# A change to a kernel

A Trainium2 kernel in Tile. Each change is traced through the code before it is run; then its result is given, and at the end why.

## The inputs

From the reference program:

~~~python
D_MODEL = 1024
BATCH = 1
SEQ = 1024
DEPTH = 1
GRID_W = 64
CTX_LEN = 256
GLA_HEADS = 4
GLA_DK = D_MODEL // 2
GLA_DV = D_MODEL
GLA_HK = GLA_DK // GLA_HEADS
GLA_HV = GLA_DV // GLA_HEADS
GLA_RANK = 16
GLA_GATE_NORM = 16.0
GLA_CHUNK = 64
CONV_CH = D_MODEL
CONV_K = 3
N_EXPERTS = 16
EC_CAPACITY = 2
D_EXPERT = 2 * D_MODEL
N_MOD = 6
EPS = 1e-6
P_IN = 2 * GLA_DK + 2 * GLA_DV + 2 * GLA_RANK + 3 * CONV_CH + 2 * D_MODEL
kernel_name = "hybrid_gla_shortconv_ecmoe_dit"
_drawn_inputs = setup_inputs
def setup_inputs(seed: int = 0) -> dict:
    key = jax.random.key(seed)
    ks = jax.random.split(key, 21)
    D = D_MODEL
    def nrm(k, shape, s):
        return jax.random.normal(k, shape, jnp.float32) * s
    return {
        "x": nrm(ks[0], (BATCH, SEQ, D), 1.0),
        "c": nrm(ks[1], (BATCH, D), 1.0),
        "ctx": nrm(ks[2], (BATCH, CTX_LEN, D), 1.0),
        "c_ctx": nrm(ks[3], (D,), 1.0),
        "w_ada": nrm(ks[4], (DEPTH, D, N_MOD * D), 0.5 * D ** -0.5),
        "b_ada": nrm(ks[5], (DEPTH, N_MOD * D), 0.01),
        "norm1_g": 1.0 + nrm(ks[6], (DEPTH, D), 0.05),
        "norm2_g": 1.0 + nrm(ks[7], (DEPTH, D), 0.05),
        "w_in": nrm(ks[8], (DEPTH, D, P_IN), D ** -0.5),
        "gla_w_a_up": nrm(ks[9], (DEPTH, 2, GLA_RANK, GLA_DK), GLA_RANK ** -0.5),
        "gla_b_a": nrm(ks[10], (DEPTH, 2, GLA_DK), 0.1),
        "gla_norm_g": 1.0 + nrm(ks[11], (DEPTH, GLA_HV), 0.05),
        "gla_w_o": nrm(ks[12], (DEPTH, GLA_DV, D), GLA_DV ** -0.5),
        "conv_w": nrm(ks[13], (DEPTH, CONV_K, CONV_CH), CONV_K ** -0.5),
        "conv_w_out": nrm(ks[14], (DEPTH, CONV_CH, D), CONV_CH ** -0.5),
        "merge_w_out": nrm(ks[15], (DEPTH, D, D), D ** -0.5),
        "router_w": nrm(ks[16], (DEPTH, D, N_EXPERTS), D ** -0.5),
        "exp_w_gate": nrm(ks[17], (DEPTH, N_EXPERTS, D, D_EXPERT), D ** -0.5),
        "exp_w_up": nrm(ks[18], (DEPTH, N_EXPERTS, D, D_EXPERT), D ** -0.5),
        "exp_w_down": nrm(ks[19], (DEPTH, N_EXPERTS, D_EXPERT, D), D_EXPERT ** -0.5),
        "final_g": 1.0 + nrm(ks[20], (D,), 0.05),
    }
def setup_inputs(seed=0):
    import zlib
    import numpy as np
    out = dict(_drawn_inputs(seed))
    spreads = {}
    factors = {'ctx': 5.584,
     'c_ctx': 8.0,
     'b_ada': 5.036,
     'norm2_g': 4.853,
     'gla_w_a_up': 2.853,
     'gla_b_a': 8.0,
     'gla_norm_g': 8.0}
    for name, (base, spread) in spreads.items():
        noise = np.random.default_rng([zlib.crc32(name.encode()), seed]).standard_normal(out[name].shape)
        drawn = base * np.exp(spread * noise) if base else spread * noise
        out[name] = __import__('jax').numpy.asarray(drawn.astype(out[name].dtype))
    for name, factor in factors.items():
        out[name] = (out[name] * factor).astype(out[name].dtype)
    return out
~~~

## The kernel

This version passes the check below. Parts that the changes do not touch are left out, as marked.

~~~python
from contextlib import ExitStack
import concourse.bass as bass
import concourse.tile as tile
from concourse import mybir
from concourse.masks import make_identity
from concourse._compat import with_exitstack
F32 = mybir.dt.float32
F32R = mybir.dt.float32r
I32 = mybir.dt.int32
U32 = mybir.dt.uint32
U8 = mybir.dt.uint8
BF16 = mybir.dt.bfloat16
AF = mybir.ActivationFunctionType
OP = mybir.AluOpType
AX = mybir.AxisListType
D = 1024
N = 1024
NCTX = 256
KT = 8
H = 4
DK = 128
DV = 256
C = 128
NCH = N // C
NE = 16
CAP = 128
DE = 2048
EPS = 1e-6
O_Q, O_K, O_V, O_G, O_LR, O_U, O_BG, O_CG, O_RG, O_RC = 0, 512, 1024, 2048, 3072, 3104, 4128, 5152, 6176, 7200
@with_exitstack
def block_kernel(ctx: ExitStack, tc, x, c, cx, c_ctx, w_ada, b_ada, norm1_g, norm2_g, w_in, w_a_up, b_a,
# ... lines 32 to 34 left out
    V, S, G, T = nc.vector, nc.scalar, nc.gpsimd, nc.tensor
# ... lines 36 to 39 left out
    def open_pool(name, side="left", bufs=1):
        cm = tc.tile_pool(name=name, bufs=bufs, side=side, reuse_waits="tile")
        return cm, cm.__enter__()
    def close(cm):
        cm.__exit__(None, None, None)
    dram = ctx.enter_context(tc.tile_pool(name="dram", bufs=1, space=bass.MemoryType.DRAM))
    psum = ctx.enter_context(tc.tile_pool(name="psum", bufs=8, space=bass.MemoryType.PSUM))
    const = ctx.enter_context(tc.tile_pool(name="const", bufs=1))
    small = ctx.enter_context(tc.tile_pool(name="small", bufs=2))
    xpool = ctx.enter_context(tc.tile_pool(name="xp", bufs=8))
    wp, wts = open_pool("wts")
    def X(name, dt=F32R):
        return xpool.tile([128, 2048], dt, name=name, tag="X", bufs=8)
    def ps(name="ps"):
        return psum.tile([128, 512], F32, name=name, tag="ps")
    def split(hi, lo, src):
        S.copy(hi, src)
        V.tensor_sub(lo, src, hi.bitcast(F32))
    def mm3(p, a, b, first, last):
        T.matmul(p, a[0], b[0], start=first, stop=False)
        T.matmul(p, a[0], b[1], start=False, stop=False)
        T.matmul(p, a[1], b[0], start=False, stop=last)
    def drain(gen, n=None):
        i = 0
        while n is None or i < n:
            try:
                next(gen)
            except StopIteration:
                return True
            i += 1
        return False
    class Stream:
        def __init__(self, units, load, halve, ahead_load, ahead_split):
            self.u, self.load, self.halve = units, load, halve
            self.al, self.asp = ahead_load, ahead_split
            self.nl = self.ns = self.nu = 0
            self.raw, self.out = {}, {}
        def fill(self, n=None):
            while self.nl < min(len(self.u), self.ns + (n or (self.al(self.ns) if callable(self.al) else self.al))):
                self.raw[self.nl] = self.load(self.u[self.nl])
                self.nl += 1
        def get(self, ahead=None):
            i = self.nu
            self.nu += 1
            want = min(len(self.u), i + 1 + (self.asp if ahead is None else ahead))
            while self.ns < want:
                self.fill()
                self.out[self.ns] = self.halve(self.u[self.ns], self.raw.pop(self.ns))
                self.ns += 1
                self.fill()
            return self.out.pop(i)
    WRAW, WHL = 3, 3
    def w_load(u):
        src, nk, cols, scale = u
        raw = wts.tile([128, 1024], F32, name="wraw", tag="wraw", bufs=WRAW)
        nc.sync.dma_start(raw.rearrange("p (k c) -> p k c", k=nk), src.rearrange("(k p) c -> p k c", p=128))
        return raw
    def w_halve(u, raw):
        src, nk, cols, scale = u
# ... lines 99 to 101 left out
        hi = wts.tile([128, 1024], F32R, name="whi", tag="whi", bufs=WHL)
        lo = wts.tile([128, 1024], F32R, name="wlo", tag="wlo", bufs=WHL)
# ... lines 104 to 115 left out
    units = []
    def uz(src, scale=None):
        units.append((src, 8, 128, scale))
    def um(src):
        units.append((src[0:512], 4, 256, None))
        units.append((src[512:1024], 4, 256, None))
# ... lines 122 to 143 left out
    def get_m():
        a, b = ws.get(2), ws.get(2)
        return lambda k: (a if k < 4 else b)(k % 4)
    mhalf = const.tile([128, 8], F32, name="mhalf")
    V.memset(mhalf, -0.5)
    def rstd_of(dst, ssq, n, cols, eng=None):
        a = small.tile([128, cols], F32, name="rs_a", tag="rs_a", bufs=4)
        r = small.tile([128, cols], F32, name="rs_r", tag="rs_r", bufs=4)
        t = small.tile([128, cols], F32, name="rs_t", tag="rs_t", bufs=4)
        eng = eng or V
        eng.tensor_scalar(a, ssq, 1.0 / n, EPS, op0=OP.mult, op1=OP.add)
        G.tensor_tensor(r, a, mhalf[:, :cols], op=OP.pow)
        eng.tensor_mul(t, r, r)
        eng.tensor_mul(t, t, a)
        eng.tensor_scalar(t, t, -0.5, 1.5, op0=OP.mult, op1=OP.add)
        eng.tensor_mul(dst, r, t)
    ident = const.tile([128, 128], F32, name="ident")
    make_identity(nc, ident)
    ones = const.tile([128, 128], F32, name="ones")
    V.memset(ones, 1.0)
    jm = small.tile([128, 2, 128], I32, name="jm", bufs=1)
    G.iota(jm, pattern=[[0, 2], [1, 128]], base=0, channel_multiplier=-1)
    maskf = const.tile([128, 256], U8, name="maskf")
    maskb = const.tile([128, 256], U8, name="maskb")
    V.tensor_scalar(maskf, jm.rearrange("p a b -> p (a b)"), 0, None, op0=OP.is_ge)
    V.tensor_scalar(maskb, jm.rearrange("p a b -> p (a b)"), 0, None, op0=OP.is_le)
    vrow = small.tile([128, 128], F32, name="vrow", bufs=1)
    V.memset(vrow, 0.0)
    r0 = 0
    VO = {}
# ... lines 174 to 186 left out
    vec = const.tile([128, 128], F32, name="vec")
    V.tensor_copy(vec, vps[:, :128])
    def vcol(nm, i=0, n=1):
        return vec[:, VO[nm] + i:VO[nm] + i + n]
    cS = const.tile([128, 2, KT], F32, name="cS")
    sg_ = small.tile([128, 2 * KT], F32, name="sg_")
    S.activation(sg_, vec[:, 0:16], AF.Exp, scale=-1.0)
    V.tensor_scalar(sg_, sg_, 1.0, None, op0=OP.add)
# ... lines 195 to 199 left out
    GB = 15
    def g4(name, dt=F32):
        return gw.tile([128, N], dt, name=name, tag="g4", bufs=GB)
    def g2(name, dt=F32):
        return gw.tile([128, 512], dt, name=name, tag="g2", bufs=4)
    q4 = g4
    def load_into(xt, src, t):
        nc.sync.dma_start(xt, src[t * 128:(t + 1) * 128, :])
        return xt
    def load_rows(src, t0, n):
        return [load_into(q4("xt"), src, t0 + t) for t in range(n)]
    def norm_rows(xs):
        for xt in xs:
            sq = gw.tile([128, D], BF16, name="sq", tag="g2", bufs=4)
            ssq = small.tile([128, 1], F32, name="ssq_h", tag="ssq_h")
            S.activation(sq, xt, AF.Square, accum_out=ssq)
            rs = small.tile([128, 1], F32, name="rs_h", tag="rs_h")
            rstd_of(rs, ssq, D, 1)
            V.tensor_scalar(xt, xt, rs, None, op0=OP.mult)
    def transposed(xs, k, p, o):
        for t, xt in enumerate(xs):
            T.transpose(p[:, o + t * 128:o + (t + 1) * 128], xt[:, k * 128:(k + 1) * 128], ident)
    def modulated(p, k, cond, hi, lo):
        w = hi.shape[1]
        y = g2("yt")
        g, b = G1[:, k, cond:cond + 1], mod[:, k, cond:cond + 1]
        if k % 2:
            V.tensor_scalar(y[:, :w], p, g, b, op0=OP.mult, op1=OP.add)
        else:
            S.activation(y[:, :w], p, AF.Identity, bias=b, scale=g)
        split(hi, lo, y[:, :w])
    xc = load_rows(cx, 0, 2)
    pairs = []
    def load_pair():
        j = len(pairs)
        t = X("adaw", F32)
        t3 = t.rearrange("p (k c) -> p k c", k=8)
        for b in range(2):
            nc.sync.dma_start(t3[:, :, b * 128:(b + 1) * 128],
                              w_ada[:, b * D + j * 128:b * D + (j + 1) * 128].rearrange("(k p) c -> p k c", p=128))
        pairs.append(t3)
    load_pair()
    lrraw = hpool.tile([128, KT, 32], F32, name="lrraw")
# ... lines 243 to 251 left out
    smask = gpool.tile([128, N + 1], BF16, name="smask")
    G.memset(smask, 1.0)
    G.memset(smask[:, 0:N + 1:C], 0.0)
    AFZ = [gpool.tile([128, 256], F32, name=f"az{d}") for d in range(2)]
    for d in range(2):
        G.memset(AFZ[d], 0.0)
    mod = const.tile([128, 16, 2], F32, name="mod")
    G1 = const.tile([128, KT, 2], F32, name="G1")
    cS32 = hpool.tile([128, KT, 32], F32, name="cS32")
    G.memset(cS32, 0.0)
    V.tensor_copy(cS32[:, :, 0:2], cS.rearrange("p a k -> p k a"))
    def ada_mm(j):
        p = ps()
        for k in range(KT):
            q = 32 * (k % 4)
            T.matmul(p[q:q + 32, :256], cS32[:, k], pairs[j][:, k], start=(k < 4), stop=(k >= 4))
        a = hpool.tile([128, 256], F32, name="ada", tag="ada", bufs=2)
        V.tensor_copy(a, p[:, :256])
        return a
    def ada_cols(j, a):
        p = ps()
        for b in range(2):
            T.transpose(p[:, b * 128:(b + 1) * 128], a[:, b * 128:(b + 1) * 128], ident)
        t = small.tile([128, 2, 2], F32, name="adat", tag="adat")
        V.tensor_reduce(t, p[:, :256].rearrange("p (b q c) -> p b c q", b=2, q=4)[:, :, 0:2, :], axis=AX.X, op=OP.add)
        V.tensor_tensor(mod[:, j:16:8, :], t, vec[:, VO["b_ada"] + j:VO["b_ada"] + 16:8, None].to_broadcast([128, 2, 2]),
                        op=OP.add)
        V.tensor_scalar(G1[:, j, :], mod[:, 8 + j, :], 1.0, vcol("g1", j), op0=OP.add, op1=OP.mult)
    def split_lr():
        for t, eng in ((lrh, 0), (lrl, 1)):
            t4 = t.rearrange("p (k a c) -> p k a c", k=8, a=4)
            if eng == 0:
                for k in range(KT):
                    S.copy(t4[:, k], lrraw[:, k, None, :].to_broadcast([128, 4, 32]))
            else:
                h4 = lrh.rearrange("p (k a c) -> p k a c", k=8, a=4)
                for k in range(KT):
                    V.tensor_tensor(t4[:, k], lrraw[:, k, None, :].to_broadcast([128, 4, 32]), h4[:, k].bitcast(F32),
                                    op=OP.subtract)
    hcX = [(q4("hch", F32R), q4("hcl", F32R)) for g in range(2)]
    hcT = [tuple(a[:, (k % 4) * 256:(k % 4 + 1) * 256] for a in hcX[k // 4]) for k in range(KT)]
    def ctx_in(k):
        p = ps()
        transposed(xc, k, p, 0)
        modulated(p[:, :NCTX], k, 1, *hcT[k])
# ... lines 297 to 302 left out
    wa = gpool.tile([96, 2, 512], F32R, name="wa")
# ... lines 304 to 311 left out
    for j in range(KT):
# ... lines 313 to 331 left out
        if j + 1 < KT:
            ctx_in(j + 1)
    def lr_out(p, w, dst):
        S.copy(dst[0:32], p[0:32, :w])
        S.copy(dst[64:96], p[64:96, :w])
        th = g2("lr_t", F32R)
        S.copy(th[32:64, :w], p[32:64, :w])
        V.tensor_sub(dst[32:64], p[32:64, :w], th[32:64, :w].bitcast(F32))
    def low_rank(src, w, dst):
        p = ps()
        for k in range(KT):
            mm3(p[:, :w], (lrh[:, k * 128:(k + 1) * 128], lrl[:, k * 128:(k + 1) * 128]), src(k), k == 0, k == KT - 1)
        lr_out(p, w, dst)
    def decay_mm(lr, d, h, p):
        T.matmul(p, wa[:, d, h * 128:(h + 1) * 128], lr, start=True, stop=True)
    def decay_in(a, m, p, d, h):
        bcol = vcol("b_a", 4 * d + h)
        S.activation(a, p, AF.Abs, bias=bcol)
        V.tensor_scalar(m, p, bcol, 0.0, op0=OP.add, op1=OP.min)
    def after(e):
        o1 = small.tile([128, 1], F32, name="o1", tag="o1")
        V.tensor_scalar(o1, e[:, 0:1], 0.0, 1.0, op0=OP.mult, op1=OP.add)
        return o1
    def scan(out, m, mk, d):
        if d == 0:
            V.tensor_tensor_scan(out, mk, m, 0.0, op0=OP.mult, op1=OP.add)
        else:
            V.tensor_tensor_scan(out[:, ::-1], mk[:, ::-1], m[:, ::-1], 0.0, op0=OP.mult, op1=OP.add)
    lrc = hpool.tile([96, NCTX], F32R, name="lrc")
    SCX = gpool.tile([128, 2, H, DV], F32, name="SCX")
# ... lines 362 to 364 left out
    def ctx_decay():
# ... lines 366 to 387 left out
        for d in range(2):
            last = NCTX - 1 if d == 0 else 0
            bl = small.tile([128, H], F32, name="bl", tag="bl")
# ... lines 391 to 399 left out
    def value_out(t, vc):
        for hf in range(2):
            (S.copy if hf else V.tensor_copy)(vc[:, hf * 512:(hf + 1) * 512], pv[t][hf])
        return vc
# ... lines 404 to 408 left out
    def hs(k, a, b):
        o = (k % 2) * 1024
        return hX[k // 2][0][:, o + a:o + b], hX[k // 2][1][:, o + a:o + b]
    def latent_half(xs, f):
        for k in range(KT):
            p = ps()
            transposed(xs, k, p, 0)
            modulated(p, k, 0, *hs(k, f * 512, (f + 1) * 512))
            yield
# ... lines 418 to 446 left out
    lrx = gpool.tile([96, N], F32R, name="lrx")
# ... lines 448 to 453 left out
    def tokens(p, w, t2):
        for b in range(2):
            t = 2 * t2 + b
            for k in range(KT):
                mm3(p[:, b * 256:(b + 1) * 256], hs(k, t * 128, (t + 1) * 128), w(k), k == 0, k == KT - 1)
    def value_block(wv, vt, t2):
        p = ps()
        tokens(p, wv, t2)
        S.copy(vt[t2 // 2][:, (t2 % 2) * 512:(t2 % 2 + 1) * 512], p)
# ... lines 463 to 471 left out
    og_d = dram.tile([8, 128, N], F32, name="og_d")
    sig_d = dram.tile([2, 8, 128, N], F32, name="sig_d")
    MID, LAST = (C // 2 - 1, C // 2), (C - 1, 0)
    def head_decay(h, E, RC, S0):
# ... lines 476 to 487 left out
        for d in range(2):
# ... lines 489 to 495 left out
            r = small.tile([128, NCH + 1], F32, name="rc", tag=f"rc{d}")
# ... lines 497 to 514 left out
    def head_start(h, RC, S0):
        for d in range(2):
            r = RC[d]
            s0 = gw.tile([128, DV], F32, name="s0", tag="sf" if d == 0 else "s0b", bufs=4 if d == 0 else 1)
            V.tensor_scalar(s0, SCX[:, d, h, :], r[:, NCH:], None, op0=OP.mult)
            S0.append(s0)
    def head_core(h, E, RC, S0, vtile, o, ssq):
        qin, kin = [E[0][0], E[1][0]], [E[0][1], E[1][1]]
        def decay_keys(d):
            kd = g4("kd")
            c0 = 0 if d == 0 else 1
            kd3, ki3 = kd.rearrange("p (c s) -> p c s", s=C), kin[d].rearrange("p (c s) -> p c s", s=C)
            V.tensor_tensor(kd3[:, c0:c0 + NCH - 1], ki3[:, c0:c0 + NCH - 1],
                            RC[d][:, c0:c0 + NCH - 1, None].to_broadcast([128, NCH - 1, C]), op=OP.mult)
            return kd
        def to_tokens(kd, kt, lo_, hi_):
            p = ps()
            for c_ in range(lo_, hi_):
                T.transpose(p[:, (c_ % 4) * 128:(c_ % 4 + 1) * 128], kd[:, c_ * 128:(c_ + 1) * 128], ident)
            S.copy(kt[:, lo_ * 128:hi_ * 128], p[:, (lo_ % 4) * 128:(lo_ % 4 + hi_ - lo_) * 128])
        def outer(kt, c_, p):
            T.matmul(p, kt[:, c_ * 128:(c_ + 1) * 128], vtile(c_), start=True, stop=True)
        def update(d, c_, p, s_in, s_out):
            V.scalar_tensor_tensor(s_out, s_in, RC[d][:, c_:c_ + 1], p, op0=OP.mult, op1=OP.add)
# ... lines 539 to 546 left out
        SB = [sb_[c_ // 4][:, (c_ % 4) * 256:(c_ % 4 + 1) * 256] for c_ in range(NCH - 1)] + [S0[1]]
# ... lines 548 to 559 left out
        SF = [S0[0]]
        def scores(j2):
            pa = ps()
            for d in range(2):
                for j in range(2):
                    c_ = 2 * j2 + j
                    T.matmul(pa[:, (2 * d + j) * 128:(2 * d + j + 1) * 128], kin[d][:, c_ * 128:(c_ + 1) * 128],
                             qin[d][:, c_ * 128:(c_ + 1) * 128], start=True, stop=True)
            for d in range(2):
                V.copy_predicated(AFZ[d], maskf if d == 0 else maskb, pa[:, d * 256:(d + 1) * 256])
            A = gw.tile([128, 256], F32, name="A", tag="A", bufs=2)
            V.tensor_add(A, AFZ[0], AFZ[1])
            return A
        def forward(j2):
            p = ps()
            cs = [c_ for c_ in (2 * j2, 2 * j2 + 1) if c_ < NCH - 1]
            for i, c_ in enumerate(cs):
                outer(ktf, c_, p[:, i * 256:(i + 1) * 256])
            for i, c_ in enumerate(cs):
                sn = gw.tile([128, DV], F32, name="sf", tag="sf", bufs=4)
                update(0, c_, p[:, i * 256:(i + 1) * 256], SF[c_], sn)
                SF.append(sn)
        A = scores(0)
        yield
        forward(0)
        for j2 in range(4):
# ... lines 586 to 596 left out
            for j in range(2):
                sq = gw.tile([128, DV], BF16, name="sqo", tag="sqo", bufs=1)
# ... lines 599 to 601 left out
            A = An
        yield
    def gate_block(which, j, f, w):
        p = ps()
        for k in range(KT):
            mm3(p, w(k), hs(k, f * 512, (f + 1) * 512), k == 0, k == KT - 1)
            if k == 3:
                yield
        sgm = g2("sgm")
        S.activation(sgm, p, AF.Sigmoid)
        nc.gpsimd.dma_start(sig_d[which, j, :, f * 512:(f + 1) * 512], sgm)
        yield
    def gates(h):
        for j in range(4):
            w = ws.get()
            for f in range(2):
                yield from gate_block(0 if h < 2 else 1, 4 * (h % 2) + j, f, w)
    def og_store(h, o, f):
        for j in range(2):
            p = ps()
            for t in range(4):
                T.transpose(p[:, t * 128:(t + 1) * 128], o[f][:, t * 256 + j * 128:t * 256 + (j + 1) * 128], ident)
            st = g2("ogs")
            S.copy(st, p)
            nc.gpsimd.dma_start(og_d[2 * h + j, :, f * 512:(f + 1) * 512], st)
    late = []
    for h in range(H):
# ... lines 629 to 661 left out
        ssq = small.tile([128, NCH], F32, name="ssq_o", tag="ssq_o")
# ... lines 663 to 668 left out
        rs = small.tile([128, NCH], F32, name="rs_o", tag="rs_o")
# ... lines 670 to 683 left out
        late.append(lambda h=h, o=o: og_store(h, o, 1))
# ... lines 685 to 689 left out
    def Y(name):
        return ypool.tile([128, 2048], F32R, name=name, tag="Y", bufs=8)
    def t2_(name):
        return cpool.tile([128, 512], F32, name=name, tag="t2", bufs=11)
    mod_d = dram.tile([4, D], F32, name="mod_d")
    onr = cpool.tile([128, 2], F32R, name="onr")
    V.tensor_copy(onr, ones[:, 0:2])
    def later_modulation():
        for i in range(8):
            acc = t2_("acc")
            c0 = 2 * D + i * 512
            for kk in range(4):
                raw = cpool.tile([128, 2, 512], F32, name="raw2", tag="raw2", bufs=1)
# ... lines 703 to 710 left out
            brow = cpool.tile([1, 512], F32, name="brow", tag="brow", bufs=1)
            nc.gpsimd.dma_start(brow, b_ada[:, c0:c0 + 512])
            ph = cpool.tile([128, 2, 512], F32, name="raw2", tag="raw2", bufs=1)
# ... lines 714 to 720 left out
    def cv(k, f):
        return cvT[k // 4][f][0][:, (k % 4) * 512:(k % 4 + 1) * 512], cvT[k // 4][f][1][:, (k % 4) * 512:(k % 4 + 1) * 512]
# ... lines 723 to 750 left out
    P_d = dram.tile([8, 128, N], F32, name="P_d")
    ogX = [[None, None], [None, None]]
    def og_load():
        for f in range(2):
            for g in range(2):
                hi, lo = X("ogh"), X("ogl")
                ogX[g][f] = (hi, lo)
                for k in range(4):
                    t = t2_("ogl")
                    nc.gpsimd.dma_start(t, og_d[4 * g + k, :, f * 512:(f + 1) * 512])
                    split(hi[:, k * 512:(k + 1) * 512], lo[:, k * 512:(k + 1) * 512], t)
                    yield
    def og(k, f):
        return ogX[k // 4][f][0][:, (k % 4) * 512:(k % 4 + 1) * 512], ogX[k // 4][f][1][:, (k % 4) * 512:(k % 4 + 1) * 512]
# ... lines 765 to 777 left out
    gt1 = cpool.tile([128, D], F32, name="gt1", tag="raw2", bufs=1)
    mgF = [[(Y("mgh"), Y("mgl")) for g in range(2)] for f in range(2)]
    mgX = [[mgF[f][g] for f in range(2)] for g in range(2)]
    def mg(k, t):
        f, o_ = t // 4, (k % 4) * 512 + (t % 4) * 128
        return mgX[k // 4][f][0][:, o_:o_ + 128], mgX[k // 4][f][1][:, o_:o_ + 128]
    MW = {}
    def merge_weights(nb):
        for kk in range(2):
            hi, lo = X("mwh"), X("mwl")
            MW[nb, kk] = (hi, lo)
            for q in range(2):
                raw = wts.tile([128, 2, 512], F32, name="wraw", tag="wraw", bufs=WRAW)
                r_ = kk * 512 + q * 256
                nc.sync.dma_start(raw, merge_w_out[r_:r_ + 256, nb * 512:(nb + 1) * 512].rearrange("(k p) c -> p k c", p=128))
                V.tensor_tensor(raw, raw, gt1[:, None, nb * 512:(nb + 1) * 512].to_broadcast([128, 2, 512]), op=OP.mult)
                split(hi[:, q * 1024:(q + 1) * 1024], lo[:, q * 1024:(q + 1) * 1024], raw.rearrange("p a b -> p (a b)"))
                yield
    for f in range(2):
# ... lines 797 to 799 left out
        for j in range(8):
            w = ws.get()
            sgm, pt = t2_("sgl"), t2_("pt")
            nc.gpsimd.dma_start(sgm, sig_d[0, j, :, f * 512:(f + 1) * 512])
            nc.gpsimd.dma_start(pt, P_d[j, :, f * 512:(f + 1) * 512])
            p = ps()
            for k in range(KT):
# ... lines 807 to 810 left out
            split(hi[:, (j % 4) * 512:(j % 4 + 1) * 512], lo[:, (j % 4) * 512:(j % 4 + 1) * 512], sgm)
            if f == 1 and j >= 3:
                drain(mw0, 1)
    mw1 = merge_weights(1)
    drain(mw1)
    close(cp)
    close(wp)
    ER1 = 3
    RING = ER1 + 8
    er1, er1p = open_pool("er1")
    eunits = []
    for e in range(NE):
        for nb in range(4):
            for src in (w_gate, w_up):
                for kk in range(2):
                    eunits.append(src[e, kk * 512:(kk + 1) * 512, nb * 512:(nb + 1) * 512])
        for n2 in range(2):
            for kk in range(4):
                eunits.append(w_down[e, kk * 512:(kk + 1) * 512, n2 * 512:(n2 + 1) * 512])
    cnt = [0]
    def ring():
        i = cnt[0]
        cnt[0] += 1
        if i % RING < ER1:
            return er1p.tile([128, 2048], F32, name="eraw", tag="eraw", bufs=ER1)
        return ypool.tile([128, 2048], F32, name="eraw2", tag="Y", bufs=8)
    xs = []
    TAIL = 4
    def e_load(src, raw=None):
        t = es.nl - len(eunits) + TAIL
        if 0 <= t < 4:
            xt = ring()
            nc.sync.dma_start(xt.rearrange("p (a c) -> p a c", a=2),
                              x1_d[t * 256:(t + 1) * 256, :].rearrange("(a p) c -> p a c", p=128))
            xs.extend([xt[:, :D], xt[:, D:]])
        if raw is None:
            raw = ring()
        nc.sync.dma_start(raw.rearrange("p (k c) -> p k c", k=4), src.rearrange("(k p) c -> p k c", p=128))
        return raw
    def e_halve(u, raw):
        hi, lo = X("ewh"), X("ewl")
        if es.ns < 4:
            S.activation(hi, raw, AF.Copy, scale=one_t)
            for q in range(4):
                q = slice(q * 512, (q + 1) * 512)
                if es.ns < 2:
                    G.tensor_sub(lo[:, q], raw[:, q], hi[:, q].bitcast(F32))
                else:
                    V.scalar_tensor_tensor(lo[:, q], raw[:, q], one_g, hi[:, q].bitcast(F32), op0=OP.mult, op1=OP.subtract)
        elif es.ns >= len(eunits) - 8:
            for q in range(4):
                q = slice(q * 512, (q + 1) * 512)
                split(hi[:, q], lo[:, q], raw[:, q])
        else:
            split(hi, lo, raw)
        return lambda k: (hi[:, k * 512:(k + 1) * 512], lo[:, k * 512:(k + 1) * 512])
    es = Stream(eunits, e_load, e_halve, lambda ns: RING + max(0, min(len(SIDE), SIDE[-1] + 1 - ns)), 2)
    SIDE = (4, 5)
    def side():
        return sp.tile([128, 2048], F32, name="side", tag="side", bufs=2)
    def e_first(*idx):
        for i in idx:
            es.raw[i] = e_load(eunits[i], side() if i in SIDE else None)
    rpc, rp = open_pool("rp", "right")
    spc, sp = open_pool("sp", "right")
    mp, mpool = open_pool("mp", "right")
    jr = mpool.tile([128, 128], I32, name="jr", tag="sq2", bufs=1)
    G.iota(jr, pattern=[[1, 128]], base=0, channel_multiplier=-1)
    oneb = rp.tile([128, 128], BF16, name="oneb")
    V.memset(oneb, 1.0)
    trib = rp.tile([128, 128], BF16, name="trib")
    V.tensor_scalar(trib, jr, 0, -1.0, op0=OP.is_le, op1=OP.mult)
    seg = rp.tile([128, 256], BF16, name="seg")
    V.memset(seg, 1.0)
    V.memset(seg[:, 0:256:8], 0.0)
    iot = mpool.tile([128, 128], I32, name="iot", tag="sq2", bufs=1)
    G.iota(iot, pattern=[[1, 128]], base=1, channel_multiplier=0)
    slots = rp.tile([128, 128], F32, name="slots")
    V.tensor_copy(slots, iot)
    pay = rp.tile([128, NE, 8, 5], BF16, name="pay")
    iop = mpool.tile([128, 2, NE, 8], I32, name="iop", tag="sq2", bufs=1)
# ... lines 892 to 895 left out
    x1_d = dram.tile([N, D], F32, name="x1_d")
    h2_d = dram.tile([N, D], F32, name="h2_d")
    mrow = mpool.tile([24, 128], F32, name="mrow", tag="x1T", bufs=1)
    nc.gpsimd.dma_start(mrow[0:16], mod_d[1:3, :].rearrange("a (r q) -> (a r) q", q=128))
    nc.gpsimd.dma_start(mrow[16:24], final_g.rearrange("(r q) -> r q", q=128))
    wr = rp.tile([128, KT, NE], F32, name="wr")
    nc.gpsimd.dma_start(wr, router_w.rearrange("(k p) e -> p k e", p=128))
    xh = [None] * 8
    def x_load(*ts):
        a = ts[0] * 128
        if len(ts) == 2:
            t2 = side().rearrange("p (a c) -> p a c", a=2)
            nc.sync.dma_start(t2, x[a:a + 256, :].rearrange("(a p) c -> p a c", p=128))
            xh[ts[0]], xh[ts[1]] = t2[:, 0], t2[:, 1]
        else:
            xh[ts[0]] = mpool.tile([128, D], F32, name="x1", tag="x1", bufs=1)
            nc.sync.dma_start(xh[ts[0]], x[a:a + 128, :])
    x_load(0, 1)
    x_load(2, 3)
    wr2 = rp.tile([128, KT, 32], F32, name="wr2")
    G.memset(wr2, 0.0)
    br = rp.tile([128, NE], F32, name="br")
    AF_ = rp.tile([128, NE, 8], F32, name="aff")
    GROUPS = ((0, 1, 2, 3), (4, 5), (6,), (7,))
    afp = [mpool.tile([128, 32 * len(g)], F32, name=f"afp{i}") for i, g in enumerate(GROUPS)]
    for a in afp:
        G.memset(a, 0.0)
    mc = rp.tile([128, 24], F32, name="mc")
    g2c = rp.tile([128, KT], F32, name="g2c")
    def router_weights():
        p = ps()
        T.transpose(p[:, :24], mrow, ident[:24, :24])
        V.tensor_copy(mc, p[:, :24])
        V.scalar_tensor_tensor(g2c, mc[:, 8:16], 1.0, vcol("g2", 0, 8), op0=OP.add, op1=OP.mult)
        V.tensor_tensor(wr2[:, :, :NE], wr, g2c[:, :, None].to_broadcast([128, KT, NE]), op=OP.mult)
        shb = mpool.tile([128, KT, 128], F32, name="shb", tag="h2", bufs=2)
        V.tensor_copy(shb, mc[:, 0:8, None].to_broadcast([128, KT, 128]))
        yield
        p = ps()
        for k in range(KT):
            T.matmul(p[:, :NE], shb[:, k], wr[:, k], start=(k == 0), stop=(k == KT - 1))
        V.tensor_copy(br, p[:, :NE])
        yield
    done = set()
    def finish_tile(t, xt):
        nc.gpsimd.dma_start(x1_d[t * 128:(t + 1) * 128, :], xt)
        sq = mpool.tile([128, D], BF16, name="sq2", tag="sq2", bufs=1)
        ssq = small.tile([128, 1], F32, name="ssq2", tag="ssq2")
        S.activation(sq, xt, AF.Square, accum_out=ssq)
        rs = small.tile([128, 1], F32, name="rs2", tag="rs2", bufs=4)
        rstd_of(rs, ssq, D, 1)
        h2 = mpool.tile([128, D], F32, name="h2", tag="h2", bufs=2)
        S.activation(h2, xt, AF.Copy, scale=rs)
        nc.gpsimd.dma_start(h2_d[t * 128:(t + 1) * 128, :], h2)
        yield
        xT = mpool.tile([128, D], F32, name="x1T", tag="x1T", bufs=1)
        for g in range(2):
            pt = ps()
            for k in range(4):
                kk = 4 * g + k
                T.transpose(pt[:, k * 128:(k + 1) * 128], xt[:, kk * 128:(kk + 1) * 128], ident)
            (S.copy if g or t < 7 else V.tensor_copy)(xT[:, g * 512:(g + 1) * 512], pt)
        yield
        pl = ps()
        for k in range(KT):
            q = 32 * (k % 4)
            T.matmul(pl[q:q + 32, :128], wr2[:, k], xT[:, k * 128:(k + 1) * 128], start=(k < 4), stop=(k >= 4))
        la = mpool.tile([128, 128], F32, name="la", tag="la", bufs=2)
        S.copy(la, pl[:, :128])
        yield
        pl = ps()
        T.transpose(pl[:, :128], la, ident)
        lg = small.tile([128, NE], F32, name="lg", tag="lg")
        V.tensor_reduce(lg, pl[:, :128].rearrange("p (g c) -> p c g", g=4)[:, :NE], axis=AX.X, op=OP.add)
        V.scalar_tensor_tensor(lg, lg, rs, br, op0=OP.mult, op1=OP.add)
        mx = small.tile([128, 1], F32, name="mx", tag="mx")
        V.tensor_reduce(mx, lg, axis=AX.X, op=OP.max, negate=True)
        sm = small.tile([128, 1], F32, name="sm", tag="sm")
        S.activation(lg, lg, AF.Exp, bias=mx, accum_out=sm)
# ... lines 975 to 978 left out
        V.tensor_scalar(af, lg, sm, None, op0=OP.mult)
# ... lines 980 to 984 left out
    def cleaned(v, h, tag, end=None):
        n, w = v.shape
        while h:
            o = mpool.tile([n, w], F32, name="bt", tag=(tag if h > 1 else end) or tag, bufs=2)
            vv, oo = (a.rearrange("p (n two h) -> p n two h", two=2, h=h) for a in (v, o))
            V.tensor_tensor(oo[:, :, 0], vv[:, :, 0], vv[:, :, 1], op=OP.max)
            V.tensor_tensor(oo[:, :, 1], vv[:, :, 0], vv[:, :, 1], op=OP.min)
            v, h = o, h // 2
            yield
        return v
    def merged(a, b, tag, end=None):
        n, w = a.shape
        m = min(2 * w, CAP)
        o = mpool.tile([n, m], F32, name="bt", tag=tag, bufs=2)
        V.tensor_tensor(o[:, :w], a, b[:, ::-1], op=OP.max)
        if m > w:
            V.tensor_tensor(o[:, w:], a, b[:, ::-1], op=OP.min)
        yield
        return (yield from cleaned(o, w // 2, tag, end))
    def group_sorted(i):
        w = afp[i].shape[1]
        a = mpool.tile([128, w], F32, name="sa", tag="sa", bufs=1)
        V.transpose(a, afp[i])
        v = mpool.tile([128, w], F32, name="sv", tag="sv", bufs=1)
# ... lines 1009 to 1014 left out
        for n in (64, 32):
            b = mpool.tile([n, v.shape[1]], F32, name="sb", tag="sb", bufs=1)
# ... lines 1017 to 1021 left out
    def sorter_groups():
        for i, g in enumerate(GROUPS):
            while not set(g) <= done:
                yield
            su[i] = yield from group_sorted(i)
    def sorter_all():
        for i in range(1, len(GROUPS) - 1):
            while i not in su:
                yield
            su["all"] = yield from merged(su["all"] if "all" in su else su[0], su[i], "s")
    one_t = rp.tile([128, 1], F32, name="one_t")
    sg_, sa_ = sorter_groups(), sorter_all()
    rw = router_weights()
    pend = []
    def step(n=7):
        for g in pend[:]:
            if drain(g, 1):
                pend.remove(g)
        for _ in range(n):
            drain(sg_, 1)
            drain(sa_, 1)
    def merge_half(t, nb):
        p = ps()
        for k in range(KT):
            hi, lo = MW[nb, k // 4]
            q = slice((k % 4) * 512, (k % 4 + 1) * 512)
            mm3(p, mg(k, t), (hi[:, q], lo[:, q]), k == 0, k == KT - 1)
            if k == 3:
                step()
        xx = xh[t][:, nb * 512:(nb + 1) * 512]
        V.tensor_tensor(xx, p, xx, op=OP.add)
        if nb == 1:
            pend.append(finish_tile(t, xh[t]))
        step()
    for t in range(4):
        merge_half(t, 0)
    x_load(4)
    e_first(0, 1, 2)
    for t in range(4):
        merge_half(t, 1)
        if t < 2:
            drain(rw, 1)
    x_load(5, 6)
    x_load(7)
    e_first(3, 4, 6, 7, 8)
    for t in range(4, 8):
        merge_half(t, 0)
        merge_half(t, 1)
    while pend:
        step(4)
    while not drain(sg_, 1):
        drain(sa_, 1)
    drain(sa_)
    tmin = mpool.tile([NE, CAP], F32, name="tmin", tag="x1T", bufs=1)
    V.tensor_tensor(tmin, su["all"][:NE], su[len(GROUPS) - 1][:NE, ::-1], op=OP.max)
    tcol = mpool.tile([NE, 1], F32, name="tcol")
    V.tensor_reduce(tcol, tmin, axis=AX.X, op=OP.min)
    V.tensor_copy(tmin, tcol[:, 0:1].to_broadcast([NE, CAP]))
    tp = ps()
    T.transpose(tp[:, :NE], tmin, ident[:NE, :NE])
    sel = mpool.tile([128, 2, NE, 8], BF16, name="sel")
    cum = mpool.tile([128, 2, NE, 8], BF16, name="cum")
# ... lines 1084 to 1087 left out
    V.tensor_tensor_scan(cum.rearrange(flat), seg, sel.rearrange(flat), 0.0, op0=OP.mult, op1=OP.add)
    pp = ps()
    T.matmul(pp[:, :256], trib, sel.rearrange(flat), start=True, stop=False)
    T.matmul(pp[:, :256], oneb, cum.rearrange(flat), start=False, stop=False)
    T.matmul(pp[:, 128:256], oneb, cum[:, 0, :, 7:8].to_broadcast([128, NE, 8]), start=False, stop=True)
    slot = rp.tile([128, NE, 8], F32, name="slot")
    sl2 = mpool.tile([128, 128], F32, name="sl2", tag="sq2", bufs=1)
# ... lines 1095 to 1102 left out
    V.tensor_copy(pay[:, :, :, 4], AF_)
    close(mp)
    e_first(9, 10, 11, 12, 5)
    es.nl = 13
    es.fill()
    epc, ep = open_pool("ep", "right")
    def gather(e):
        oh = ep.tile([128, 8, CAP], BF16, name="oh", tag="oh", bufs=1)
        V.tensor_tensor(oh, slots[:, None, :].to_broadcast([128, 8, CAP]), slot[:, e, :, None].to_broadcast([128, 8, CAP]),
                        op=OP.is_equal)
        p = ps()
        for t in range(8):
            T.matmul(p[:, :5], oh[:, t], pay[:, e, t], start=(t == 0), stop=(t == 7))
        ig = small.tile([128, 2], F32, name="ig", tag="ig", bufs=3)
        V.tensor_reduce(ig[:, 0:1], p[:, 0:2], axis=AX.X, op=OP.add)
        V.tensor_reduce(ig[:, 1:2], p[:, 2:5], axis=AX.X, op=OP.add)
        idc = small.tile([128, 1], U32, name="idc", tag="idc", bufs=3)
        V.tensor_copy(idc, ig[:, 0:1])
        xe = ep.tile([128, D], F32, name="xe", tag="xe", bufs=1)
        nc.gpsimd.indirect_dma_start(out=xe, out_offset=None, in_=h2_d[:, :],
                                     in_offset=bass.IndirectOffsetOnAxis(ap=idc[:, :1], axis=0))
        return idc, xe, ig[:, 1:2], ig[:, 0:1]
    def expert_in(xe):
        hi = ep.tile([128, D], F32R, name="xeh", tag="xeh", bufs=1)
        lo = ep.tile([128, D], F32R, name="xel", tag="xel", bufs=1)
        for g in range(2):
            pt = ps()
            for k in range(4):
                kk = 4 * g + k
                T.transpose(pt[:, k * 128:(k + 1) * 128], xe[:, kk * 128:(kk + 1) * 128], ident)
            y = ep.tile([128, 512], F32, name="xey", tag="sge", bufs=2)
            for k in range(4):
                q = slice(k * 128, (k + 1) * 128)
                S.activation(y[:, q], pt[:, q], AF.Identity, bias=mc[:, 4 * g + k:4 * g + k + 1],
                             scale=g2c[:, 4 * g + k:4 * g + k + 1])
            split(hi[:, g * 512:(g + 1) * 512], lo[:, g * 512:(g + 1) * 512], y)
        return lambda k: (hi[:, k * 128:(k + 1) * 128], lo[:, k * 128:(k + 1) * 128])
    nxt = gather(0)
    one_g = rp.tile([128, 1], F32, name="one_g")
    V.tensor_scalar(one_g, nxt[3], 0.0, 1.0, op0=OP.mult, op1=OP.add)
    gt2 = ep.tile([128, D], F32, name="gt2")
    xe_ = expert_in(nxt[1])
    for e in range(NE):
# ... lines 1146 to 1151 left out
        def hidden_T(nb, sg):
            if nb == 0:
                hdX.extend(sp.tile([128, 2048], F32R, name=f"hd{i}", tag="side", bufs=2) for i in range(2))
            hi, lo = (a[:, nb * 512:(nb + 1) * 512] for a in hdX)
            pt = ps()
            for k in range(4):
                T.transpose(pt[:, k * 128:(k + 1) * 128], sg[:, k * 128:(k + 1) * 128], ident)
            split(hi, lo, pt)
            hd[nb] = (hi, lo)
        prev = None
        for nb in range(4):
            pg, pu = ps(), ps()
            for p in (pg, pu):
                for kk in range(2):
                    w = es.get()
                    for k in range(4):
                        K = 4 * kk + k
                        mm3(p, xT(K), w(k), K == 0, K == KT - 1)
                if p is pg and prev is not None:
                    hidden_T(*prev)
            sg = ep.tile([128, 512], F32, name="sge", tag="sge", bufs=2)
            S.activation(sg, pg, AF.Silu)
            V.tensor_tensor(sg, pu, sg, op=OP.mult)
            if e == 0 and nb == 0:
                nc.gpsimd.dma_start(gt2, mod_d[3:4, :].to_broadcast([128, D]))
            prev = (nb, sg)
        ye = ep.tile([128, D], F32, name="ye", tag="ye", bufs=1)
        if e == NE - 1:
            it = ep.tile([128, N], I32, name="it", tag="xe", bufs=1)
            G.iota(it, pattern=[[1, N]], base=0, channel_multiplier=0)
            oT = ep.tile([128, N], F32R, name="oT", tag="xel", bufs=1)
            V.tensor_scalar(oT, it, nxt[3], None, op0=OP.is_equal)
            fg = ep.tile([128, D], F32, name="fg", tag="xeh", bufs=1)
            def spread(n):
                p = ps()
                for k in range(4):
                    dg = ep.tile([128, 128], F32, name="dg", tag="oh", bufs=1)
                    S.activation(dg, ident, AF.Copy, scale=mc[:, 16 + 4 * n + k:17 + 4 * n + k])
                    T.matmul(p[:, k * 128:(k + 1) * 128], ones, dg, start=True, stop=True)
                S.copy(fg[:, n * 512:(n + 1) * 512], p)
            ssq = small.tile([128, 8, 2], F32, name="ssq3", bufs=1)
            yeX = X("yeX")
            def add_last(t, n):
                p = ps()
                st = oT[:, t * 128:(t + 1) * 128]
                if n == 0:
                    T.matmul(p, st, yeX[:, 0:512], start=True, stop=False)
                    T.matmul(p, st, yeX[:, 512:1024], start=False, stop=True)
                else:
                    T.matmul(p, st.bitcast(F32), ye[:, 512:1024], start=True, stop=True)
                xx = xs[t][:, n * 512:(n + 1) * 512]
                V.tensor_tensor(xx, p, xx, op=OP.add)
                sq = ep.tile([128, 512], F32, name="sq4", tag="sge", bufs=2)
                S.activation(sq, xx, AF.Square, accum_out=ssq[:, t, n:n + 1])
        for n2 in range(2):
            p = ps()
            for kk in range(4):
                w = es.get()
                if n2 == 0 and kk == 2:
                    hidden_T(*prev)
                if n2 == 0 and kk < 2 and e == NE - 1:
                    spread(kk)
                for k in range(4):
                    K = 4 * kk + k
                    q = slice(k * 128, (k + 1) * 128)
                    mm3(p, (hd[kk][0][:, q], hd[kk][1][:, q]), w(k), K == 0, K == 15)
                if e == NE - 1 and n2 == 1 and kk < 3:
                    for t in range(3 * kk, min(8, 3 * kk + 3)):
                        add_last(t, 0)
            if n2 == 0 and e + 1 < NE:
                xe_ = expert_in(nxt[1])
            V.scalar_tensor_tensor(ye[:, n2 * 512:(n2 + 1) * 512], p, gate,
                                   gt2[:, n2 * 512:(n2 + 1) * 512], op0=OP.mult, op1=OP.mult)
            if e == NE - 1 and n2 == 0:
                split(yeX[:, 0:512], yeX[:, 512:1024], ye[:, 0:512])
        if e < NE - 1:
            nc.gpsimd.indirect_dma_start(out=x1_d[:, :], out_offset=bass.IndirectOffsetOnAxis(ap=idc[:, :1], axis=0),
                                         in_=ye, in_offset=None, compute_op=OP.add)
    def last_rows(g):
        n = len(g)
        rs = small.tile([128, 3], F32, name="rs3", tag="rs3", bufs=4)
        sq = small.tile([128, 3], F32, name="sq3", tag="sq3", bufs=4)
        G.tensor_add(sq[:, :n], ssq[:, g[0]:g[0] + n, 0], ssq[:, g[0]:g[0] + n, 1])
        rstd_of(rs[:, :n], sq[:, :n], D, n, G)
        for i, t in enumerate(g):
            V.scalar_tensor_tensor(xs[t], xs[t], rs[:, i:i + 1], fg, op0=OP.mult, op1=OP.mult)
            nc.sync.dma_start(out[t * 128:(t + 1) * 128, :], xs[t])
    groups = ((0,), (1, 2), (3, 4), (5, 6, 7))
# ... lines 1240 to 1244 left out
    last_rows(groups[-1])
    close(epc)
    close(spc)
    close(rpc)
    close(yp)
    close(er1)
_INS = ["x", "c", "ctx", "c_ctx", "w_ada", "b_ada", "norm1_g", "norm2_g", "w_in", "gla_w_a_up", "gla_b_a",
        "gla_norm_g", "gla_w_o", "conv_w", "conv_w_out", "merge_w_out", "router_w",
        "exp_w_gate", "exp_w_up", "exp_w_down", "final_g"]
def kernel(**inputs):
    import numpy as _np
# ... lines 1256 to 1259 left out
    for name in _INS:
        a = _np.ascontiguousarray(inputs[name])
        arrays[f"in_{name}_dram"] = a
        args.append(nc.dram_tensor(f"in_{name}_dram", a.shape, mybir.dt.from_np(a.dtype), kind="ExternalInput").ap())
    o = nc.dram_tensor("out_0_dram", (1, N, D), F32, kind="ExternalOutput").ap()
# ... lines 1265 to 1269 left out
~~~

## The check

Each version is built for the chip and then run in the instruction-level simulator with its race detector on. The run must end, and the outputs must be finite and agree with the reference within bounds. A version can fail by a data race, a semaphore race, a deadlock, NaN or inf, wrong values, a read of memory that it has not written, or a refusal by the build. The simulator fills memory that was never written with NaN and refuses most reads of bytes that still belong to an earlier tile. Tile gives a tile its slot at its first write; tiles of one tag take their slots in the order in which the code first writes them, while other ready work may be reordered; a deadlock over slots is found when the kernel is built.

## Change 1, to the kernel above

~~~diff
--- before.py
+++ after.py
@@ -48,8 +48,11 @@
     small = ctx.enter_context(tc.tile_pool(name="small", bufs=2))
     xpool = ctx.enter_context(tc.tile_pool(name="xp", bufs=8))
     wp, wts = open_pool("wts")
+    nx = [0]
     def X(name, dt=F32R):
-        return xpool.tile([128, 2048], dt, name=name, tag="X", bufs=8)
+        i = nx[0] % 8
+        nx[0] += 1
+        return xpool.tile([128, 2048], dt, name=name, tag="X" if i < 6 else "X2", bufs=6 if i < 6 else 2)
     def ps(name="ps"):
         return psum.tile([128, 512], F32, name=name, tag="ps")
     def split(hi, lo, src):
@@ -816,7 +819,7 @@
     close(cp)
     close(wp)
     ER1 = 3
-    RING = ER1 + 8
+    RING = ER1 + 8 + 1 + 2
     er1, er1p = open_pool("er1")
     eunits = []
     for e in range(NE):
@@ -831,8 +834,13 @@
     def ring():
         i = cnt[0]
         cnt[0] += 1
-        if i % RING < ER1:
+        i %= RING
+        if i < ER1:
             return er1p.tile([128, 2048], F32, name="eraw", tag="eraw", bufs=ER1)
+        if i == ER1 + 8:
+            return er2p.tile([128, 2048], F32, name="eraw3", tag="eraw3", bufs=1)
+        if i > ER1 + 8:
+            return xpool.tile([128, 2048], F32, name="eraw4", tag="X2", bufs=2)
         return ypool.tile([128, 2048], F32, name="eraw2", tag="Y", bufs=8)
     xs = []
     TAIL = 4
@@ -848,8 +856,8 @@
         nc.sync.dma_start(raw.rearrange("p (k c) -> p k c", k=4), src.rearrange("(k p) c -> p k c", p=128))
         return raw
     def e_halve(u, raw):
-        hi, lo = X("ewh"), X("ewl")
-        if es.ns < 4:
+        hi, lo = (xpool.tile([128, 2048], F32R, name=n, tag="X", bufs=6) for n in ("ewh", "ewl"))
+        if es.ns < 3:
             S.activation(hi, raw, AF.Copy, scale=one_t)
             for q in range(4):
                 q = slice(q * 512, (q + 1) * 512)
@@ -865,7 +873,7 @@
             split(hi, lo, raw)
         return lambda k: (hi[:, k * 512:(k + 1) * 512], lo[:, k * 512:(k + 1) * 512])
     es = Stream(eunits, e_load, e_halve, lambda ns: RING + max(0, min(len(SIDE), SIDE[-1] + 1 - ns)), 2)
-    SIDE = (4, 5)
+    SIDE = (6, 7)
     def side():
         return sp.tile([128, 2048], F32, name="side", tag="side", bufs=2)
     def e_first(*idx):
@@ -880,7 +888,7 @@
     V.memset(oneb, 1.0)
     trib = rp.tile([128, 128], BF16, name="trib")
     V.tensor_scalar(trib, jr, 0, -1.0, op0=OP.is_le, op1=OP.mult)
-    seg = rp.tile([128, 256], BF16, name="seg")
+    seg = mpool.tile([128, 256], BF16, name="seg")
     V.memset(seg, 1.0)
     V.memset(seg[:, 0:256:8], 0.0)
     iot = mpool.tile([128, 128], I32, name="iot", tag="sq2", bufs=1)
@@ -895,10 +903,10 @@
         V.tensor_copy(pay[:, :, :, i], iop[:, i])
     x1_d = dram.tile([N, D], F32, name="x1_d")
     h2_d = dram.tile([N, D], F32, name="h2_d")
-    mrow = mpool.tile([24, 128], F32, name="mrow", tag="x1T", bufs=1)
-    nc.gpsimd.dma_start(mrow[0:16], mod_d[1:3, :].rearrange("a (r q) -> (a r) q", q=128))
-    nc.gpsimd.dma_start(mrow[16:24], final_g.rearrange("(r q) -> r q", q=128))
-    wr = rp.tile([128, KT, NE], F32, name="wr")
+    mrow = mpool.tile([32, 128], F32, name="mrow", tag="x1T", bufs=1)
+    nc.gpsimd.dma_start(mrow[0:24], mod_d[1:4, :].rearrange("a (r q) -> (a r) q", q=128))
+    nc.gpsimd.dma_start(mrow[24:32], final_g.rearrange("(r q) -> r q", q=128))
+    wr = mpool.tile([128, KT, NE], F32, name="wr")
     nc.gpsimd.dma_start(wr, router_w.rearrange("(k p) e -> p k e", p=128))
     xh = [None] * 8
     def x_load(*ts):
@@ -912,7 +920,7 @@
             nc.sync.dma_start(xh[ts[0]], x[a:a + 128, :])
     x_load(0, 1)
     x_load(2, 3)
-    wr2 = rp.tile([128, KT, 32], F32, name="wr2")
+    wr2 = mpool.tile([128, KT, 32], F32, name="wr2")
     G.memset(wr2, 0.0)
     br = rp.tile([128, NE], F32, name="br")
     AF_ = rp.tile([128, NE, 8], F32, name="aff")
@@ -920,12 +928,12 @@
     afp = [mpool.tile([128, 32 * len(g)], F32, name=f"afp{i}") for i, g in enumerate(GROUPS)]
     for a in afp:
         G.memset(a, 0.0)
-    mc = rp.tile([128, 24], F32, name="mc")
+    mc = rp.tile([128, 32], F32, name="mc")
     g2c = rp.tile([128, KT], F32, name="g2c")
     def router_weights():
         p = ps()
-        T.transpose(p[:, :24], mrow, ident[:24, :24])
-        V.tensor_copy(mc, p[:, :24])
+        T.transpose(p[:, :32], mrow, ident[:32, :32])
+        V.tensor_copy(mc, p[:, :32])
         V.scalar_tensor_tensor(g2c, mc[:, 8:16], 1.0, vcol("g2", 0, 8), op0=OP.add, op1=OP.mult)
         V.tensor_tensor(wr2[:, :, :NE], wr, g2c[:, :, None].to_broadcast([128, KT, NE]), op=OP.mult)
         shb = mpool.tile([128, KT, 128], F32, name="shb", tag="h2", bufs=2)
@@ -955,6 +963,7 @@
                 kk = 4 * g + k
                 T.transpose(pt[:, k * 128:(k + 1) * 128], xt[:, kk * 128:(kk + 1) * 128], ident)
             (S.copy if g or t < 7 else V.tensor_copy)(xT[:, g * 512:(g + 1) * 512], pt)
+        yield
         yield
         pl = ps()
         for k in range(KT):
@@ -1033,7 +1042,7 @@
     sg_, sa_ = sorter_groups(), sorter_all()
     rw = router_weights()
     pend = []
-    def step(n=7):
+    def step(n=4):
         for g in pend[:]:
             if drain(g, 1):
                 pend.remove(g)
@@ -1046,7 +1055,7 @@
             hi, lo = MW[nb, k // 4]
             q = slice((k % 4) * 512, (k % 4 + 1) * 512)
             mm3(p, mg(k, t), (hi[:, q], lo[:, q]), k == 0, k == KT - 1)
-            if k == 3:
+            if k in (1, 3, 5):
                 step()
         xx = xh[t][:, nb * 512:(nb + 1) * 512]
         V.tensor_tensor(xx, p, xx, op=OP.add)
@@ -1063,7 +1072,7 @@
             drain(rw, 1)
     x_load(5, 6)
     x_load(7)
-    e_first(3, 4, 6, 7, 8)
+    e_first(3, 6, 4, 5, 8)
     for t in range(4, 8):
         merge_half(t, 0)
         merge_half(t, 1)
@@ -1102,8 +1111,9 @@
     V.tensor_tensor(AF_, AF_, pay[:, :, :, 3], op=OP.subtract)
     V.tensor_copy(pay[:, :, :, 4], AF_)
     close(mp)
-    e_first(9, 10, 11, 12, 5)
-    es.nl = 13
+    er2c, er2p = open_pool("er2", "right")
+    e_first(9, 10, 11, 12, 13, 14, 15, 7)
+    es.nl = 16
     es.fill()
     epc, ep = open_pool("ep", "right")
     def gather(e):
@@ -1141,6 +1151,14 @@
     one_g = rp.tile([128, 1], F32, name="one_g")
     V.tensor_scalar(one_g, nxt[3], 0.0, 1.0, op0=OP.mult, op1=OP.add)
     gt2 = ep.tile([128, D], F32, name="gt2")
+    def spread(dst, c0, n):
+        p = ps()
+        dg = ep.tile([128, 4, 128], F32, name="dg", tag="oh", bufs=1)
+        for k in range(4):
+            S.activation(dg[:, k], ident, AF.Copy, scale=mc[:, c0 + 4 * n + k:c0 + 4 * n + k + 1])
+        for k in range(4):
+            T.matmul(p[:, k * 128:(k + 1) * 128], ones, dg[:, k], start=True, stop=True)
+        S.copy(dst[:, n * 512:(n + 1) * 512], p)
     xe_ = expert_in(nxt[1])
     for e in range(NE):
         idc, gate = nxt[0], nxt[2]
@@ -1172,25 +1190,18 @@
             sg = ep.tile([128, 512], F32, name="sge", tag="sge", bufs=2)
             S.activation(sg, pg, AF.Silu)
             V.tensor_tensor(sg, pu, sg, op=OP.mult)
-            if e == 0 and nb == 0:
-                nc.gpsimd.dma_start(gt2, mod_d[3:4, :].to_broadcast([128, D]))
+            if e == 0 and nb < 2:
+                spread(gt2, 16, nb)
             prev = (nb, sg)
-        ye = ep.tile([128, D], F32, name="ye", tag="ye", bufs=1)
+        ye = ep.tile([128, D], F32, name="ye", tag="xe", bufs=1)
         if e == NE - 1:
             it = ep.tile([128, N], I32, name="it", tag="xe", bufs=1)
             G.iota(it, pattern=[[1, N]], base=0, channel_multiplier=0)
             oT = ep.tile([128, N], F32R, name="oT", tag="xel", bufs=1)
             V.tensor_scalar(oT, it, nxt[3], None, op0=OP.is_equal)
             fg = ep.tile([128, D], F32, name="fg", tag="xeh", bufs=1)
-            def spread(n):
-                p = ps()
-                for k in range(4):
-                    dg = ep.tile([128, 128], F32, name="dg", tag="oh", bufs=1)
-                    S.activation(dg, ident, AF.Copy, scale=mc[:, 16 + 4 * n + k:17 + 4 * n + k])
-                    T.matmul(p[:, k * 128:(k + 1) * 128], ones, dg, start=True, stop=True)
-                S.copy(fg[:, n * 512:(n + 1) * 512], p)
             ssq = small.tile([128, 8, 2], F32, name="ssq3", bufs=1)
-            yeX = X("yeX")
+            yeX = xpool.tile([128, 2048], F32R, name="yeX", tag="X", bufs=6)
             def add_last(t, n):
                 p = ps()
                 st = oT[:, t * 128:(t + 1) * 128]
@@ -1210,7 +1221,7 @@
                 if n2 == 0 and kk == 2:
                     hidden_T(*prev)
                 if n2 == 0 and kk < 2 and e == NE - 1:
-                    spread(kk)
+                    spread(fg, 24, kk)
                 for k in range(4):
                     K = 4 * kk + k
                     q = slice(k * 128, (k + 1) * 128)
@@ -1244,6 +1255,7 @@
             last_rows(groups[i - 1])
     last_rows(groups[-1])
     close(epc)
+    close(er2c)
     close(spc)
     close(rpc)
     close(yp)
~~~

### Trace

1. The hunks in order.
- `X`: a counter splits the 8 slots into tag "X" (6) and tag "X2" (2).
- `RING` goes from 11 to 14. `ring()` gains one `er2p` slot and two "X2" slots.
- `e_halve`: hi and lo come from tag "X" with bufs 6. The special branch now covers `es.ns < 3`.
- `SIDE` becomes (6, 7).
- `seg`, `wr` and `wr2` move from `rp` to `mpool`.
- `mrow` is [32,128] and takes `mod_d[1:4]`. `mc` is [128,32] and the transpose uses `ident[:32, :32]`.
- `finish_tile` gets a second `yield` after the `xT` copies.
- `step` defaults to n=4. `merge_half` calls it at k 1, 3 and 5, plus the end.
- The `e_first` lists are reordered, `es.nl = 16`, and pool `er2` opens on the right.
- `spread(dst, c0, n)` is hoisted, `dg` is [128,4,128], and `gt2` is filled by `spread` instead of a DMA.
- `ye` goes to tag "xe", `yeX` to tag "X". `er2c` is closed.

2. Ring arithmetic. Do the loads line up with freed slots? `e_first(0,1,2)` takes ring 0..2 (`er1`). `e_first(3,6,4,5,8)` takes ring 3 for unit 3, a side tile for 6, and ring 4, 5, 6 for 4, 5, 8. The last list takes ring 7..10 for 9..12, ring 11 (`er2p`) for 13, ring 12 and 13 ("X2") for 14 and 15, and a side tile for 7. That is 14 ring tiles and 2 side tiles, so `es.nl = 16` is right. With ns=0, `fill` allows 14+2=16 and loads nothing. With ns=1 the limit is 17, and unit 16 takes ring 0, which unit 0 has left. With ns=6 the limit is 22, and unit 21 takes ring 5, held by unit 5. With ns=7 it is 7+15=22, with ns=8 it is 8+14=22, and neither loads. With ns=9 it is 23, and unit 22 takes ring 20%14=6, that of unit 8. The order holds.

3. "Y" slots: `mgF` holds 8. Four of them (f=0) are last read by merges of t 0..3, and the second list needs four "Y" tiles (3, 4, 5, 8). The other four serve 9..12. This closes on `f, o_ = t // 4`.

4. "X" with 6 slots. `get` halves up to i+2, so three pairs are live, exactly 6. The pair for i+2 waits on the matmuls of i-1, which stand earlier in the code. At the end `yeX` makes a seventh: lo of unit len-2 waits for unit len-4, whose matmuls come later in the code. Is that a cycle? Those matmuls need only `hd` and w(len-4), already split, so they are ready work and free the slot. The same pattern exists in `get_m`, where `ws.get(2), ws.get(2)` asks for four pairs with `WHL` 3. No cycle appears. For the merge weights, the tiles visible come in groups of eight (`ogX` 8, `MW` 8); hidden `X` calls cannot be counted.

5. Tag "xe", bufs 1: `xe(e+1)` is read by `expert_in(nxt[1])`, which precedes the first write of `ye` in the n2=0 trip. At e=15 `it` is written by the iota and read for `oT` before `ye` is first written. Slots go by first write, so this order works. The call of `gather` inside the loop is on a left-out line.

6. `gt2` by `spread`: `mrow` rows 16..23 are `mod_d` row 3 and rows 24..31 are `final_g`. `gt2` uses c0=16 and `fg` c0=24, both consistent. `later_modulation` uses `cpool`, closed by `close(cp)`, so row 3 is produced before `mrow` loads. `gt2` is filled at nb 0 and 1, ahead of its first read at n2=0. `dg` is 2048 bytes, the size of `oh`.

7. Space in the expert phase, bytes per partition. X 65536, Y 65536, er1 24576, sp 16384, er2 8192: 180224. `ep`: oh 2048, xe, xeh, xel, gt2 4096 each, sge 4096: 22528, making 202752. `rp`: oneb 256, trib 256, slots 512, pay 1280, br 64, aff 512, mc 128, g2c 32, slot 512, one_t and one_g 64: 3616, making 206368. `const` as printed is 2336, making 208704. `small` as printed, padded to 32 bytes, is about 3712, making about 212416. The Trainium skill puts about 208 KiB (about 212,800) as usable after the descriptor scratch. It fits by some 400 bytes on the printed tiles; left-out tiles could change that, so no finding rests on it.

8. The generator pacing. Who writes `br`, and when? `router_weights` has two parts: the first ends at its first `yield` after `wr2` and `shb`; the second runs `V.tensor_copy(br, p[:, :NE])`. Each part is traced by one `drain(rw, 1)`, issued after `merge_half(0, 1)` and after `merge_half(1, 1)`.

The reader is `V.scalar_tensor_tensor(lg, lg, rs, br, ...)` in `finish_tile`, after the `yield` that follows `S.copy(la, ...)`. In the changed version the yields before it are: after the `h2_d` store (1), after `xT` (2), the added one (3), and after `la` (4). The fifth `next` reads `br`.

By hand:
- `merge_half(0, 1)`: its steps at k=1, 3, 5 find `pend` empty. `finish_tile(0)` is appended and the closing `step()` is next 1.
- `drain(rw, 1)`: `wr2` is written, `br` is not.
- `merge_half(1, 1)`: k=1 is next 2 (`xT`), k=3 is next 3 (empty), k=5 is next 4 (the `wr2` matmuls and `la`). Then `finish_tile(1)` is appended and the closing `step()` is next 5 for tile 0: transpose, reduce, and the read of `br`.
- Only then does the second `drain(rw, 1)` write `br`.

9. Does the passing version escape by its count? It has three yields and steps at k=3 and the end: next 1 closes `merge_half(0, 1)`, next 2 and 3 fall in `merge_half(1, 1)`, `br` is written, and next 4 at k=3 of `merge_half(2, 1)` reads it. The added `yield` delays by one, while the two added steps advance by two, so the read moves ahead of the write.

10. Could reordering repair it? Dependencies follow trace order: the read is traced with no earlier writer of `br`, and the later copy becomes a write after a read. `br = rp.tile(...)` has no memset. The write of `wr2` does precede its read, so `br` is the only tile misplaced here. The read therefore meets a tile with no slot yet, or bytes that belong to nothing or to an earlier tile.

11. Weighing: the ring, slot, tag and `gt2` changes trace cleanly, and the space sum is close but not shown to exceed. The read of `br` before its write is certain on every schedule, because it is in the traced order. The forecast is a read of memory that was never written, met in the router logits of tile 0; the NaN that would follow comes later.

Verdict before the run: it reads memory that it has not written, or goes out of bounds (chance of passing: 4 in 100).

### Result

The version read memory that it had not written, or went out of bounds.

~~~text
RuntimeError: Attempt to read data for sbuf tensor br_8675 (id: 902) accessed memory that's potentially conflicting with
  - ld_m_4364 (line 205, id: 478)
  - brow_6893 (line 714, id: 709)
~~~

## Trying a fix

Steps 8 to 10 found this fault. The tensor `br_8675` (id 902) is the tile they name. The listed conflicts, `ld_m_4364` (line 205, id 478) and `brow_6893` (line 714, id 709), are earlier owners of bytes that no write of `br` had yet claimed. Both parts of `rw` must precede `merge_half(1, 1)`.

~~~diff
--- before.py
+++ after.py
@@ -1069,6 +1069,6 @@
     for t in range(4):
         merge_half(t, 1)
-        if t < 2:
-            drain(rw, 1)
+        if t == 0:
+            drain(rw, 2)
     x_load(5, 6)
     x_load(7)
~~~

After `merge_half(0, 1)` both parts are traced, so `br` is written before the fifth `next` of tile 0 reads it. `wr2` keeps its place, and `shb` still takes the second "h2" slot, behind tile 0's `h2` and ahead of tile 1's. No byte is added. The remaining risk is a second fault in the larger ring, the smaller "X" tag or the shared "xe" slot that the first one hid; the traced orders there appear sound. Chance of passing: 84 in 100.

The patched version passed the check.

The pass confirms that `br` now has its write before tile 0's read, in the simulator; the patched version was not run on a chip. It cures the fault and keeps every part of change 1, giving up only the later place of the second part of `rw`, its matmuls and the copy into `br`. "Both parts of `rw` must precede `merge_half(1, 1)`" is too strong: `br` need only be written before that call's closing `step()`, and `wr2` before its k=5 step.

## Why change 1 failed

A tile's read needs a write traced before it, and in interleaved generators the trace order is the order of their `next` calls. The code decides this. Before change 1 only the pace protected `br`: its read came at k=3 of `merge_half(2, 1)`, the first step after the second `drain(rw, 1)`. The repair puts a real write first.

A chip would be harmed too (not run): by the code, tile 0's logits would take leftover bytes as router bias.

The trace in hindsight. The forecast was right in its class and its tile. Step 8 decided it, by counting `next` calls against `drain(rw, 1)`, and step 9 showed why the earlier pace escaped. The result settles step 7's space doubt, since the kernel was built and ran up to this read. Step 10 left several possibilities open; the message shows bytes potentially of earlier tiles. Steps 4, 5 and 7 leaned partly on left-out lines and said so; step 6's claim that row 3 of `mod_d` is ready also does, through the partly hidden `later_modulation`, without saying so. The patched version's pass bears these out for the simulator. Step 11 named the wrong form: the simulator refused the read over bytes potentially of earlier tiles, it did not report memory that was never written, and the run shows no NaN.

To carry over. When a change alters how often interleaved generators are stepped, or adds a `yield`, recount for each tile passed between them which `next` traces its first write and which its first read.
